# A change to a kernel

A Trainium2 kernel in raw Bass. Each change is traced through the code before it is run; then its result is given, and at the end why.

## The inputs

From the reference program:

~~~python
D_MODEL = 1024
BATCH = 1
SEQ = 512
DEPTH = 2
PLE_DIM = 256
HEAD_DIM = 64
SB_WIDTH = D_MODEL // 4
SB_HEADS = SB_WIDTH // HEAD_DIM
MLA_WIDTH = D_MODEL // 2
MLA_HEADS = MLA_WIDTH // HEAD_DIM
MLA_NOPE_DIM = 64
MLA_ROPE_DIM = 32
MLA_V_DIM = HEAD_DIM
MLA_Q_RANK = 384
MLA_KV_RANK = 256
CONV_WIDTH = D_MODEL // 4
CONV_K = 3
MIX_WIDTH = SB_WIDTH + MLA_WIDTH + CONV_WIDTH
IN_SIZES = (SB_WIDTH, SB_WIDTH, SB_WIDTH,
            MLA_Q_RANK, MLA_KV_RANK, MLA_ROPE_DIM,
            CONV_WIDTH, CONV_WIDTH, CONV_WIDTH)
IN_WIDTH = sum(IN_SIZES)
D_FF = 2816
Q_BLOCK = 128
ROPE_BASE = 10000.0
EPS = 1e-6
NEG_INF = -1e30
DEPTH_2 = 1
POOL_WINDOWS = (2, 4, 8, 16)
POOL_GROUPS = len(POOL_WINDOWS)
POOL_WIDTH = D_MODEL // 2
POOL_GROUP_DIM = POOL_WIDTH // POOL_GROUPS
RNN_WIDTH = D_MODEL
RNN_HEADS = 16
RNN_HEAD_DIM = RNN_WIDTH // RNN_HEADS
RNN_CONV = 4
LRU_C = 8.0
D_FF_2 = 3 * D_MODEL
FFN_CONV = 3
N_BRANCH = 2
RMS_EPS = 1e-6
IN_POOL = POOL_WIDTH
def setup_inputs(seed=0):
    out = dict(first_inputs(seed))
    for name, value in second_inputs(seed + 1).items():
        if name != "x":
            out[name + "_2"] = value
    return out
def setup_inputs(seed=0):
    import zlib
    import numpy as np
    out = dict(_drawn_inputs(seed))
    spreads = {}
    factors = {'g_mla_q': 7.43,
     'g_mla_kv': 4.621,
     'g_ffn2_post': 2.736,
     'g_ple_pre': 3.691,
     'g_mix_post_2': 2.882,
     'pool_scale_2': 3.359,
     'b_rg_gates_2': 50.554,
     'g_ffn_post_2': 3.14,
     'ffn_conv_b_2': 8.0,
     'g_ple_gate_2': 8.0,
     'g_ple_post_2': 6.029,
     'conv_b_2': 3.296}
    for name, (base, spread) in spreads.items():
        noise = np.random.default_rng([zlib.crc32(name.encode()), seed]).standard_normal(out[name].shape)
        drawn = base * np.exp(spread * noise) if base else spread * noise
        out[name] = __import__('jax').numpy.asarray(drawn.astype(out[name].dtype))
    for name, factor in factors.items():
        out[name] = (out[name] * factor).astype(out[name].dtype)
    return out
~~~

## The kernel

This version passes the check below. Parts that the changes do not touch are left out, as marked.

~~~python
from contextlib import ExitStack
import numpy as np
import concourse.bass as bass
from concourse import mybir
F32 = mybir.dt.float32
F32R = mybir.dt.float32r
I32 = mybir.dt.int32
ACT = mybir.ActivationFunctionType
ALU = mybir.AluOpType
AXX = mybir.AxisListType.X
P = 128
T = 512
TC = T // P
D = 1024
DC = D // P
LAYERS = 2
# ... lines 17 to 25 left out
ROPE = 32
QK = HD + ROPE
# ... lines 28 to 35 left out
HALF = T // 2
# ... lines 37 to 39 left out
    def done(self, *events):
        self.count += self.step
        for event in events:
            assert self.table.get(event, self.count) == self.count, event
            self.table[event] = self.count
        return self.handle, self.step
    def at(self, *event):
        return self.handle, self.table[event] if self.counted else 1
# ... lines 48 to 64 left out
STAGES = ("ffn", "mix", "ffn", "ple") * LAYERS + ("mix2", "ffn", "ple")
LAST = len(STAGES) - 1
# ... lines 67 to 70 left out
        self.a, self.units, self.place = a, [], {}
        for s, kind in enumerate(STAGES):
# ... lines 73 to 84 left out
        source = self.a[name][layer, first:first + k * P, col:col + width]
        return source.rearrange("(k p) n -> p k n", p=P), (k, width)
    def heads(self, name, layer, first, width, lo, hi):
        source = self.a[name][layer, first:first + P, :].rearrange("p (h c) -> p h c", c=width)
# ... lines 89 to 91 left out
        gate, up, down, width, shift = (
            ("w_up_2", "w_up_2", "w_down_2", FF2, FF2) if s > 8 else
            ("w1_gate", "w1_up", "w1_down", FF, 0) if s % 4 == 0 else ("w2_gate", "w2_up", "w2_down", FF, 0))
# ... lines 95 to 117 left out
        def gate(c):
            for kp in range(4):
                self.add((s, "gate", c, kp), self.rows("w_ple_gate" + tail, l, 2 * kp * P, 2, c * 512, 512))
        for part in ((lambda: gate(0), proj, lambda: gate(1)) if s == LAST else (proj, lambda: gate(0), lambda: gate(1))):
# ... lines 122 to 138 left out
        tile, before, last, ring = [], [], {}, 0
# ... lines 140 to 148 left out
def build_program(nc, a, consts_dram, out):
    with ExitStack() as ctx:
# ... lines 151 to 158 left out
        def at(name, shape, dt, offset):
            return nc.alloc_sbuf_tensor_at(name, shape, dt, offset=int(offset))
# ... lines 161 to 165 left out
        X = sb("X", [P, DC, T])
        HH = sb("HH", [P, DC, T], F32R)
        HL = sb("HL", [P, DC, T], F32R)
# ... lines 169 to 172 left out
        R = sb("R", [P, T])
        RP = sb("RP", [P, T])
        G = [sb(f"G{i}", [P, T]) for i in range(2)]
        U = [sb(f"U{i}", [P, T]) for i in range(2)]
# ... lines 177 to 186 left out
        ones = consts[:, P:2 * P]
# ... lines 188 to 191 left out
        inv_count = consts[:, 8 * P + 1:8 * P + 17]
        inv = consts[:, 8 * P:8 * P + 1]
# ... lines 194 to 201 stand in the diff
        HIDL = hid_tile("HIDL", [P, 24, T], 48, F32R)
        Y = hid_tile("Y", [P, DC, T], 0)
# ... lines 204 to 228 left out
        rows32 = slice(HD, HD + ROPE)
        PTOK = hid_tile("PTOK", [P, TC, PLE], 44)
        PTL = hid_tile("PTL", [P, 2, T], 44, F32R)
# ... lines 232 to 237 stand in the diff
            WL.append(hid_tile(f"WL{NSPLIT + i}", [P, UNIT], kb + 4, F32R))
        LX = hid_tile("LX", [P, DC, T], 0)
# ... lines 240 to 253 left out
        ps = [ctx.enter_context(nc.psum_tensor(f"ps{i}", [P, T], F32)) for i in range(8)]
# ... lines 255 to 257 left out
        pe = sem("s_tensor")
        act = sem("s_scalar")
        vec = sem("s_vector")
# ... lines 261 to 270 left out
        W = Weights(a)
        tile_of, before_in_tile = W.tiles()
        first_units = [W.first(s) for s in range(len(STAGES))]
# ... lines 274 to 280 left out
        for part in second_rows:
# ... lines 282 to 289 left out
        def pre_gain(s, n):
            if s > 7:
                return gain(("g_mix_pre", "g_ffn_pre", "g_ple_gate")[s - 8], s, n)
            return gain(("g_ffn1_pre", "g_mix_pre", "g_ffn2_pre", "g_ple_pre")[s % 4], s, n)
        def post_gain(s, n):
            if s > 7:
                return gain(("g_mix_post", "g_ffn_post", "g_ple_post")[s - 8], s, n)
            return gain(("g_ffn1_post", "g_mix_post", "g_ffn2_post", "g_ple_post")[s % 4], s, n)
        def col2(name, n):
            return par[:, cs[name] + n:cs[name] + n + 1]
        def groups(s):
# ... lines 301 to 329 stand in the diff
                e.wait_ge(*pe.at("unit", W[s - 1, "down", (11, 5, 9, 13)[tile_of[u] - NSPLIT]]))
            elif s and STAGES[s - 1] == "mix":
                e.wait_ge(*pe.at("unit", W[s - 1, "out", 0]))
            elif before_in_tile[u] is not None:
                e.wait_ge(*pe.at("unit", before_in_tile[u]))
        def split_high(e, u):
            n = W.size(u)
            e.wait_ge(*landed[u % NRAW].at(u))
            tiles_free(e, u)
            e.activation(WH[tile_of[u]][:, 0:n], raw[u % NRAW][:, 0:n], ACT.Copy).then_inc(*high.done((u,)))
        def split_low(e, u):
            n = W.size(u)
            e.wait_ge(*high.at(u))
            e.tensor_tensor(WL[tile_of[u]][:, 0:n], raw[u % NRAW][:, 0:n], WH[tile_of[u]][:, 0:n].bitcast(F32),
                            ALU.subtract).then_inc(*low.done((u,)))
# ... lines 345 to 428 left out
        def tensor_start(e):
            e.wait_ge(*identity_in.at("identity"))
            for h in range(2):
# ... lines 432 to 438 stand in the diff
                                           ident)
                    if n % 2:
                        last.then_inc(*pe.done(("x_turned", h, n // 2)))
                if h == 0:
# ... lines 443 to 465 stand in the diff
                e.wait_ge(*low.at(u))
                for i, bank in enumerate(banks):
                    for wait in free[i] if kp == 0 else ():
                        e.wait_ge(*wait)
                    for j in range(2):
                        kc = 2 * kp + j
                        if i == 0:
                            e.wait_ge(*vec.at("h_low", s, 1, kc))
# ... lines 474 to 481 left out
        def tensor_first_group(e, s, name, cols, free, between=None):
            units = first_units[s]
            for h in range(2):
                for kp, u in enumerate(units):
# ... lines 486 to 488 left out
                    for i in range(4):
# ... lines 490 to 492 left out
                        for j in range(2):
                            kc = 2 * kp + j
                            if i == 0:
                                e.wait_ge(*vec.at("h_low", s, h, kc))
# ... lines 497 to 502 left out
                        if s and h == 0 and kp == 1 and i == 1:
# ... lines 504 to 522 stand in the diff
                for wait in ready(k):
# ... lines 524 to 549 left out
        def tensor_last_rows(e, s, units, operand, ready, free):
# ... lines 551 to 553 left out
            for h in range(2):
                order = ([(k, b) for k in held for b in range(4)] + [(k, b) for b in range(4, DC) for k in held]
                         if h == 0 else [(k, b) for b in range(DC) for k in held])
                for k, b in order:
                    u = units[k]
                    if h == 0 and b == 0:
                        e.wait_ge(*low.at(u))
# ... lines 561 to 567 stand in the diff
                                wide_l[:, part(h)], False, k == nk - 1, h == 1)
# ... lines 569 to 575 left out
        def tensor_ffn(e, s):
            n_groups = groups(s)
            def cols(i, j):
                first = (i % 2) * 512 + j * 256 + (i // 2) * P
# ... lines 580 to 596 left out
        def tensor_embeddings(e, s, c, first_bank, free):
            u = W[s, "proj", c]
            e.wait_ge(*low.at(u))
            e.wait_ge(*vec.at("tokens_low", s, 1))
            for i in range(4):
                b = first_bank + i
                for wait in free[i]:
                    e.wait_ge(*wait)
                for j in range(2):
                    w = wide(i, j)
                    last = trio(e, ps[b][:], high_of(u)[:, w], low_of(u)[:, w], PTH[:, j, :], PTL[:, j, :],
                                j == 0, j == 1)
                last.then_inc(*pe.done(*[("embedding", s, 4 * c + i)] + ([("unit", u)] if i == 3 else [])))
                if c == 0 and i == 1 and s < LAST:
# ... lines 611 to 621 stand in the diff
            for h in range(2):
                for i in range(4):
                    b = 4 + i
                    if h:
                        e.wait_ge(*vec.at("gated", s, 0, b))
                    else:
                        e.wait_ge(*(act.at("x_scale", s) if b == 7 else act.at("embedding", s, b)))
# ... lines 629 to 641 left out
        def tensor_last(e, s):
            tensor_first_group(e, s, "gate", wide, rows_free(s - 1), lambda: tensor_tokens(e, s, 5, PTOK2))
            tensor_embeddings(e, s, 0, 4, [[act.at("y_scale", s - 1, 1)], [vec.at("tokens_low", s, 0)],
                                           [vec.at("tokens_low", s, 1)], [act.at("x_scale", s)]])
            tensor_embeddings(e, s, 1, 0, [[vec.at("gated", s, b)] for b in range(4)])
            for i in range(4):
                b = 4 + i
                e.wait_ge(*act.at("embedding", s, i))
                for kp in range(4):
# ... lines 651 to 653 left out
                    for j in range(2):
                        kc = 2 * kp + j
                        w = wide(i, j)
                        last = trio(e, ps[b][:], high_of(u)[:, w], low_of(u)[:, w], HH[:, kc, :], HL[:, kc, :],
                                    kc == 0, kc == DC - 1)
                    events = ([("gate", s, b)] if kp == 3 else []) + ([("unit", u)] if i == 3 else [])
# ... lines 660 to 666 stand in the diff
        def tensor_mix(e, s):
            def in_group(no, cols, banks, free, after=None):
                tensor_group(e, s, f"in{no}", [W[s, "in", no, kp] for kp in range(4)], cols, banks, free, after)
            def narrow(i, j):
                return slice(j * 256 + i * P, j * 256 + i * P + P)
            def with_rope(i, j):
                first = j * 512 + (i * P if i < 3 else 320)
# ... lines 674 to 821 left out
        def tensor_mix2(e, s):
# ... lines 823 to 842 left out
            def pair(n):
                return lambda: [gates(n), gates(n + 1)]
# ... lines 845 to 863 left out
        def tensor_store(e):
            for half in range(2):
                for t in range(TC):
# ... lines 867 to 872 left out
                    last.then_inc(*pe.done(("out", half, t)))
        def ln_exp_table(e):
            e.preload_act_table_set("natural_log_exp_and_others")
        def inverse_root(e, dst, source, width, *event):
# ... lines 877 to 947 stand in the diff
                {"ffn": scalar_ffn, "mix": scalar_mix, "mix2": scalar_mix2, "ple": scalar_last if s == LAST else scalar_ple}[kind](e, s)
            for t in range(TC):
                e.wait_ge(*pe.at("out", 0, t))
                e.activation(otok[:, t, 0:512], ps[t][:], ACT.Copy).then_inc(*act.done(("out", 0, t)))
        def scalar_start(e):
            copies = []
            first = 0
            for name, k in layer_rows:
                source = a[name] if len(a[name].shape) == 3 else a[name].rearrange("l (a n) -> l a n", a=1)
                copies.append((ptile[first:first + k, 0:LAYERS, :], source.rearrange("l a (r p) -> (a r) l p", p=P)))
                first += k
            for i, part_rows in enumerate(second_rows):
                first = 0
                for name, k in part_rows:
                    source = a[name][0]
                    source = (source.rearrange("(a r p) -> (a r) p", a=1, p=P) if len(source.shape) == 1
                              else source.rearrange("a (r p) -> (a r) p", p=P))
                    copies.append((ptile[first:first + k, LAYERS + i, :], source))
                    first += k
            for n, (target, source) in enumerate(copies):
                last = n == len(copies) - 1
                e.dma_start(target, source).then_inc(*params_in.done(("params",) if last else ("param", n)))
# ... lines 970 to 987 stand in the diff
                e.activation(table[:], table[:], ACT.Sin).then_inc(*act.done((name,)))
            e.wait_ge(*consts_in.at("consts"))
            for i, c0 in enumerate((0, 5 * P, 6 * P)):
                e.activation(masks[:, i, :], consts[:, c0:c0 + P], ACT.Copy).then_inc(*act.done(("masks", i)))
# ... lines 992 to 1024 left out
        def scalar_sigmoid(e, s, n, columns, event):
            e.wait_ge(*vec.at("gated", *event[1:]))
            e.activation(Y[:, n, columns], Y[:, n, columns], ACT.Sigmoid).then_inc(*act.done(event))
        def scalar_ple(e, s):
# ... lines 1029 to 1034 left out
            for n in range(4):
                scalar_sigmoid(e, s, n, slice(0, T), ("gate", s, n))
            split_high(e, rest[2])
            split_high(e, rest[3])
# ... lines 1039 to 1054 stand in the diff
            scalar_tokens(e, s, 5)
            scalar_x_scale(e, s)
            for kp in range(2):
                split_high(e, W[s, "gate", 1, kp])
            for c in range(2):
                for n in range(4 * c, 4 * c + 4):
                    e.wait_ge(*pe.at("embedding", s, n))
                    e.activation(E[:, n, :], ps[(4 + n) % 8][:], ACT.Copy).then_inc(*act.done(("embedding", s, n)))
# ... lines 1063 to 1070 left out
        def scalar_mix(e, s):
# ... lines 1072 to 1105 left out
            for b in range(2):
                e.wait_ge(*pe.at("q_nope", s, b))
                for q in range(2):
                    e.activation(QM[0:HD, 2 * b + q, :], ps[b][q * HD:(q + 1) * HD, :], ACT.Copy,
                                 scale=QK ** -0.5).then_inc(*act.done(("q_nope", s, b) if q else ("q_nope", s, b, 0)))
# ... lines 1111 to 1253 left out
        def stt(e, o, in0, scalar, in1, op0, op1):
            return e.scalar_tensor_tensor(out=o, in0=in0, scalar=scalar, in1=in1, op0=op0, op1=op1)
# ... lines 1256 to 1262 left out
        def vector_start(e):
            e.memset(eps[:], EPS)
            e.memset(tiny[:], 1e-37)
# ... lines 1266 to 1272 stand in the diff
            for i, w in enumerate(widths):
                e.wait_ge(*pe.at("params", i))
                e.tensor_copy(par[:, first:first + w], ps[i][:, 0:w]).then_inc(*vec.done(("param", i)))
                first += w
            e.wait_ge(*vec.at("param", len(widths) - 1))
            for l in range(LAYERS):
                for name in ("g_ffn1_post", "g_ffn2_post"):
                    c = l * widths[0] + cp[name]
# ... lines 1281 to 1301 stand in the diff
            e.wait_ge(*consts_in.at("consts"))
            e.wait_ge(*vec.at("angle", 0))
            e.tensor_scalar(ang[:], ang[:], inv, None, ALU.mult).then_inc(*vec.done(("angle",)))
            for name, t, quarter in (("sin", sinT, 0.0), ("cos", cosT, 0.25)):
                e.wait_ge(*(vec.at("angle") if name == "sin" else vec.at("sin")))
                e.tensor_scalar(turns[:], ang[:], 1.0 / TWO_PI, quarter, ALU.mult, ALU.add).then_inc(*vec.done((name, 0)))
                e.wait_ge(*vec.at(name, 0))
                e.tensor_scalar(turns[:], turns[:], MAGIC, MAGIC, ALU.add, ALU.subtract).then_inc(*vec.done((name, 1)))
                e.wait_ge(*vec.at(name, 1))
                stt(e, t[:], turns[:], -C1, ang[:], ALU.mult, ALU.add).then_inc(*vec.done((name, 2)))
                for i, c in enumerate((-C2, -C3)):
                    e.wait_ge(*vec.at(name, 2 + i))
                    stt(e, t[:], turns[:], c, t[:], ALU.mult, ALU.add).then_inc(*vec.done((name, 3 + i)))
                e.wait_ge(*vec.at(name, 4))
# ... lines 1316 to 1365 stand in the diff
                e.tensor_tensor(PTL[:, c, :], ps[bank + c][:], PTH[:, c, :].bitcast(F32), ALU.subtract
                                ).then_inc(*vec.done(("tokens_low", s, c)))
        def scaled(e, o, bank, s, *event):
            return e.tensor_tensor(o, ps[bank][:], R[:], ALU.mult).then_inc(*vec.done(event))
# ... lines 1370 to 1424 left out
        def vector_gate(e, s, n, columns, *event):
            e.wait_ge(*pe.at("gate", *event))
            e.tensor_tensor(Y[:, n, columns], ps[n][:, columns], R[:, columns], ALU.mult).then_inc(*vec.done(
                ("gated", *event)))
        def vector_gated(e, s, n, columns, gate, *events):
            e.wait_ge(*act.at("gate", *gate))
            e.tensor_tensor(Y[:, n, columns], Y[:, n, columns], E[:, n, columns], ALU.mult).then_inc(*vec.done(*events))
        def vector_ple(e, s):
# ... lines 1433 to 1437 left out
            e.wait_ge(*act.at("x_scale", s))
            for n in range(4):
                vector_gate(e, s, n, slice(0, T), s, n)
            split_low(e, rest[2])
            for n in range(4):
                vector_gated(e, s, n, slice(0, T), (s, n), ("y", s, 0, n), ("y", s, 1, n))
# ... lines 1444 to 1455 stand in the diff
            vector_tokens(e, s, 5)
            split_low(e, W[s, "gate", 1, 0])
            e.wait_ge(*act.at("x_scale", s))
            for n in range(4):
# ... lines 1460 to 1468 stand in the diff
            for n in range(DC):
                if n >= 4:
                    vector_gate(e, s, n, slice(0, T), s, n)
                vector_gated(e, s, n, slice(0, T), (s, n), ("y", s, n))
                e.wait_ge(*vec.at("y", s, n))
                e.tensor_tensor(X[:, n, :], X[:, n, :], Y[:, n, :], ALU.add).then_inc(*vec.done(("x_out", n)))
        def vector_mix(e, s):
# ... lines 1476 to 1506 left out
            for c in range(5):
                g, scale = ((gain("g_mla_q", s, c), RP) if c < 3 else (gain("g_mla_kv", s, c - 3), U[1]))
# ... lines 1509 to 1609 left out
            def turned(n):
                hd, i, b = n // TC, n % TC, n % 2
                e.wait_ge(*pe.at("turned", s, n))
                if hd > 1:
                    e.wait_ge(*pe.at("lat_values", s, hd - 2))
                e.tensor_copy(PT[hd % 2][:, 0:i + 1, i * P:(i + 1) * P],
                              ps[2 + b][:, 0:(i + 1) * P].rearrange("p (j c) -> p j c", j=i + 1)
                              ).then_inc(*vec.done(("turned", s, n)))
# ... lines 1618 to 1640 left out
        def vector_mix2(e, s):
# ... lines 1642 to 1776 left out
            fetch(3)
# ... lines 1778 to 1809 stand in the diff
            e.wait_ge(*act.at("latent_square", s, 2))
            e.wait_ge(*pool.at("q_pair", s))
            e.tensor_tensor(CS[:, 0, :], CS[:, 0, :], CS[:, 2, :], ALU.add).then_inc(*pool.done(("q_squares", s)))
            e.wait_ge(*act.at("latent_square", s, 4))
            e.tensor_tensor(CS[:, 3, :], CS[:, 3, :], CS[:, 4, :], ALU.add).then_inc(*pool.done(("kv_squares", s)))
            for m in range(ROUNDS):
                j, b = key_tile(m), m % 2
                if 0 < j < TC - 1:
                    rest = slice((j + 1) * P, T)
                    e.wait_ge(*vec.at("sb_running", s, m))
                    e.wait_ge(*pe.at("sb_sum", s, m - 1))
                    if m > 1 and 0 < key_tile(m - 1) < TC - 1:
                        e.wait_ge(*pool.at("sb_running", s, m - 1))
                    e.tensor_tensor(SS[b][:, rest], SS[1 - b][:, rest], SP[b][:, rest], ALU.add
                                    ).then_inc(*pool.done(("sb_running", s, m)))
# ... lines 1825 to 1882 left out
    half = ROPE // 2
# ... lines 1884 to 1906 left out
~~~

## The check

Each version is built for the chip and then run in the instruction-level simulator with its race detector on. The run must end, and the outputs must be finite and agree with the reference within bounds. A version can fail by a data race, a semaphore race, a deadlock, NaN or inf, wrong values, a read of memory that it has not written, or a refusal by the build. The simulator fills memory that was never written with NaN and refuses most reads of bytes that still belong to an earlier tile.

## Change 1, to the kernel above

~~~diff
--- before.py
+++ after.py
@@ -194,8 +194,6 @@
         identr, mask_sb, mask_mla = masks[:, 0, :], masks[:, 1, :], masks[:, 2, :]
         cosT = at("cosT", [P, T], F32, rope_at)
         sinT = at("sinT", [P, T], F32, rope_at + 2 * KB)
-        SQ = [G[i // 2][:, i % 2 * HALF:(i % 2 + 1) * HALF] for i in range(4)]
-        ACC = {"y": U[0], "x": U[1]}
         def hid_tile(name, shape, kb, dt=F32):
             return at(name, shape, dt, hid_at + kb * KB)
         HIDH = hid_tile("HIDH", [P, 24, T], 0, F32R)
@@ -232,6 +230,10 @@
         PTH = hid_tile("PTH", [P, 2, T], 92, F32R)
         PTOK2 = hid_tile("PTOK2", [P, TC, PLE], 76)
         E = hid_tile("E", [P, DC, T], 28)
+        SQY = [hid_tile(f"SQY{i}", [P, HALF], 24 + i) for i in range(2)]
+        SQX = [U[1], hid_tile("SQX", [P, T], 26)]
+        TOTAL_Y = [U[0][:, h * HALF:(h + 1) * HALF] for h in range(2)]
+        TOTAL_X = [G[0], G[1]]
         ES = hid_tile("ES", [P, DC, T], 76)
         for i, kb in enumerate((16, 52, 60, 68)):
             WH.append(hid_tile(f"WH{NSPLIT + i}", [P, UNIT], kb, F32R))
@@ -301,29 +303,21 @@
             return (FF2 if s > 8 else FF) // 256
         def part(h):
             return slice(h * HALF, (h + 1) * HALF)
-        def turn_steps(s):
-            if STAGES[s] == "ple":
-                return (("g", 4), ("y", 4), ("x", 0), ("x", 1), ("g", 5), ("x", 2), ("y", 5), ("x", 3), ("g", 6),
-                        ("x", 4), ("y", 6), ("x", 5), ("g", 7), ("x", 6), ("y", 7), ("x", 7))
-            steps = [("y", 0), ("y", 1)]
-            for n in range(DC):
-                steps += [("y", n + 2)] * (n + 2 < DC) + [("x", n)]
-            return steps
-        def square_order(s):
-            order = []
-            if s and STAGES[s - 1] == "ple":
-                order += [("y", s - 1, h, n) for h in range(2) for n in range(4)]
-                order += [("y", s - 1, 0, n) for n in range(4, DC)]
-            elif s:
-                order += [("y", s - 1, 0, n) for n in range(DC)]
-            if s:
-                order += [("x", s, 0, n) if kind == "x" else ("y", s - 1, 1, n)
-                          for kind, n in turn_steps(s - 1) if kind != "g"]
-            else:
-                order += [("x", 0, 0, n) for n in range(DC)]
-            return order + [("x", s, 1, n) for n in range(DC)]
-        squares = [q for s in range(len(STAGES)) for q in square_order(s)]
-        square_place = {q: i for i, q in enumerate(squares)}
+        def pair(tile, m, h):
+            return tile[:, 2 * m:2 * m + 2, part(h)]
+        def two(tile):
+            return tile[:].rearrange("p (c t) -> p c t", c=2)
+        def y_squares():
+            for s in range(LAST):
+                if STAGES[s] == "ple":
+                    order = [(h, n) for first in (0, 4) for h in range(2) for n in range(first, first + 4)]
+                else:
+                    order = [(h, n) for h in range(2) for n in range(DC)]
+                yield from ((s, h, n) for h, n in order if n)
+        y_order = list(y_squares())
+        y_place = {q: i for i, q in enumerate(y_order)}
+        def y_at(s, h, n):
+            return (vec if STAGES[s] == "ple" else act).at("y", s, h, n)
         def tiles_free(e, u):
             s = next((s for s in range(1, len(STAGES)) if u in first_units[s]), None)
             if s and STAGES[s - 1] == "ffn":
@@ -432,7 +426,7 @@
                 e.wait_ge(*x_in[h].at("x", 2 * h + 1))
                 for n in range(DC):
                     if h and n % 2 == 0:
-                        e.wait_ge(*vec.at("x", 0, 0, n + 1))
+                        e.wait_ge(*vec.at("x", 0, 0, n // 2))
                     for t in range(2):
                         first = n % 2 * HALF + t * P
                         last = e.transpose(ps[4 + n // 2][:, first:first + P], xtok[:, 2 * h + t, n * P:(n + 1) * P],
@@ -443,23 +437,24 @@
                     e.wait_ge(*params_in.at("params"))
                     for i, w in enumerate(widths):
                         e.transpose(ps[i][:, 0:w], ptile[0:w, i, :], ident[0:w, 0:w]).then_inc(*pe.done(("params", i)))
-        def tensor_squares(e, q, o, h=None):
-            kind, s = q
-            columns = slice(0, T) if h is None else part(h)
-            for half in (0, 1) if h is None else (h,):
-                e.wait_ge(*pool.at("sum", kind, s, half, DC - 1))
-            e.matmul(o, ones, ACC[kind][:, columns], start=True, stop=True).then_inc(*pe.done(
-                ("squares", q) if h is None else ("squares", q, h)))
+        def tensor_x_squares(e, s, h):
+            e.wait_ge(*vec.at("x_sum", s, h))
+            e.matmul(ps[7][:, part(h)], ones, TOTAL_X[h][:, part(0)], start=True, stop=True).then_inc(*pe.done(
+                ("x_squares", s, h)))
+        def tensor_y_squares(e, s, h, bank):
+            e.wait_ge(*vec.at("y_sum", s, h, DC - 1))
+            e.matmul(ps[bank][:, part(0)], ones, TOTAL_Y[h], start=True, stop=True).then_inc(*pe.done(
+                ("y_squares", s, h)))
         def tensor_first_squares(e, s):
             if STAGES[s] == "ple":
                 for b in range(4):
                     e.wait_ge(*vec.at("gated", s, b))
             else:
-                e.wait_ge(*vec.at("y", s, 1, 0))
-            tensor_squares(e, ("y", s), ps[0][:, part(0)], 0)
+                e.wait_ge(*y_at(s, 1, 0))
+            tensor_y_squares(e, s, 0, 0)
         def tensor_second_squares(e, s, bank):
-            e.wait_ge(*vec.at("gated" if STAGES[s] == "ple" else "y", s, 1, bank))
-            tensor_squares(e, ("y", s), ps[bank][:, part(0)], 1)
+            e.wait_ge(*(vec.at("gated", s, 1, bank) if STAGES[s] == "ple" else y_at(s, 1, bank)))
+            tensor_y_squares(e, s, 1, bank)
         def tensor_group(e, s, name, units, cols, banks, free, after=None):
             for kp, u in enumerate(units):
                 wh, wl = high_of(u), low_of(u)
@@ -504,19 +499,19 @@
                             tensor_second_squares(e, s - 1, 4)
                     if h and kp == 2:
                         e.wait_ge(*act.at("x_scale", s, 0))
-                        tensor_squares(e, ("x", s), ps[7][:, part(1)], 1)
+                        tensor_x_squares(e, s, 1)
                 if h == 0:
-                    if s:
-                        e.wait_ge(*vec.at("gated" if STAGES[s - 1] == "ple" else "y", s - 1, 1, 7))
+                    if s == 0:
+                        e.wait_ge(*vec.at("x", 0, 1, 3))
                     else:
-                        e.wait_ge(*vec.at("x", 0, 1, 7))
-                    tensor_squares(e, ("x", s), ps[7][:, part(0)], 0)
+                        e.wait_ge(*(vec.at("gated", s - 1, 1, 7) if STAGES[s - 1] == "ple" else y_at(s - 1, 1, 7)))
+                    tensor_x_squares(e, s, 0)
                     if between:
                         between()
         def rows_free(s):
             if STAGES[s] == "ple":
                 return [[act.at("y_scale", s, 0)]] + [[vec.at("gated", s, b)] for b in range(1, 4)]
-            return [[act.at("y_scale", s, 0)]] + [[vec.at("y", s, 1, b)] for b in range(1, 4)]
+            return [[act.at("y_scale", s, 0)]] + [[y_at(s, 1, b)] for b in range(1, 4)]
         def tensor_first_rows(e, units, operand, ready, free):
             for k, u in enumerate(units[:-NSPLIT]):
                 e.wait_ge(*low.at(u))
@@ -561,7 +556,7 @@
                         for wait in ready(k):
                             e.wait_ge(*wait)
                     if h and k == held[0]:
-                        e.wait_ge(*vec.at("y", s, 0, b))
+                        e.wait_ge(*y_at(s, 0, b))
                     c = slice(b * P, (b + 1) * P)
                     wide_h, wide_l = operand(k)
                     last = trio(e, ps[b][:, part(h)], high_of(u)[:, c], low_of(u)[:, c], wide_h[:, part(h)],
@@ -611,11 +606,12 @@
                     tensor_second_squares(e, s - 1, 7)
         def tensor_ple(e, s):
             tensor_embeddings(e, s, 0, 0, rows_free(s - 1))
-            tensor_embeddings(e, s, 1, 4, [[vec.at("y", s - 1, 1, b)] for b in range(4, 7)] +
+            tensor_embeddings(e, s, 1, 4, [[y_at(s - 1, 1, b)] for b in range(4, 7)] +
                               [[act.at("y_scale", s - 1, 1)]])
             def both_squares():
                 e.wait_ge(*act.at("embedding", s, 7))
-                tensor_squares(e, ("x", s), ps[7][:])
+                for h in range(2):
+                    tensor_x_squares(e, s, h)
             tensor_group(e, s, "gate", [W[s, "gate", 0, kp] for kp in range(4)], wide, range(4),
                          [[act.at("embedding", s, b)] for b in range(4)], {2: both_squares})
             units = [W[s, "gate", 1, kp] for kp in range(4)]
@@ -660,7 +656,7 @@
                     if events:
                         last.then_inc(*pe.done(*events))
                 if i == 1:
-                    e.wait_ge(*pool.at("embedding_sum"))
+                    e.wait_ge(*vec.at("embedding_sum", DC - 1))
                     e.wait_ge(*act.at("embedding", s, 4))
                     e.matmul(ps[0][:], ones, ES[:, 0, :], start=True, stop=True).then_inc(*pe.done(
                         ("embedding_squares",)))
@@ -877,71 +873,72 @@
             e.activation(dst, source, ACT.Ln, bias=eps[:, 0:1], scale=1.0 / width).then_inc(*act.done((*event, "ln")))
             e.wait_ge(*act.at(*event, "ln"))
             e.activation(dst, dst, ACT.Exp, scale=-0.5).then_inc(*act.done(event))
-        def scalar_square(e, kind, s, h, n, source):
-            i = square_place[kind, s, h, n]
-            if i >= 4:
-                k_, s_, h_, n_ = squares[i - 4]
-                e.wait_ge(*pool.at("sum", k_, s_, h_, max(1, n_)))
-            e.activation(SQ[i % 4], source, ACT.Square).then_inc(*act.done(("square", kind, s, h, n)))
         def scalar_x_scale(e, s):
-            if STAGES[s] == "ple" and s < LAST:
-                e.wait_ge(*pe.at("squares", ("x", s)))
-                inverse_root(e, R[:], ps[7][:], D, "x_scale", s)
-                return
             for h in range(2):
-                e.wait_ge(*pe.at("squares", ("x", s), h))
+                e.wait_ge(*pe.at("x_squares", s, h))
                 inverse_root(e, R[:, part(h)], ps[7][:, part(h)], D, *(("x_scale", s) if h else ("x_scale", s, 0)))
         def scalar_y_scale(e, s, h, bank):
-            e.wait_ge(*pe.at("squares", ("y", s), h))
+            e.wait_ge(*pe.at("y_squares", s, h))
             inverse_root(e, RP[:, part(h)], ps[bank][:, part(0)], D, "y_scale", s, h)
+        def scalar_y_square(e, s, h, n, source):
+            target = TOTAL_Y[h]
+            if n:
+                i = y_place[s, h, n]
+                target = SQY[i % 2][:]
+                if i >= 2:
+                    e.wait_ge(*vec.at("y_sum", *y_order[i - 2]))
+            e.activation(target, source, ACT.Square).then_inc(*act.done(("y_square", s, h, n)))
+        def scalar_products(e, s, h, n):
+            e.wait_ge(*pe.at("y", s, h, n))
+            scalar_y_square(e, s, h, n, ps[n][:, part(h)])
+            e.activation(Y[:, n, part(h)], ps[n][:, part(h)], ACT.Copy, scale=post_gain(s, n)).then_inc(*act.done(
+                ("y", s, h, n)))
+        def scalar_input(e, s, h, m):
+            e.wait_ge(*vec.at("x", s, h, m))
+            for n in (2 * m, 2 * m + 1):
+                e.activation(HH[:, n, part(h)], X[:, n, part(h)], ACT.Copy, scale=pre_gain(s, n)).then_inc(*act.done(
+                    ("h_high", s, h, n)))
+            if m >= 2:
+                if m == 3 or h == 1:
+                    e.wait_ge(*vec.at("x_pairs", s, h, m - 2) if m == 3 else vec.at("x_pairs", s, 0, 2))
+            elif m == 1 and h:
+                e.wait_ge(*vec.at("x_pairs", s, 0, 3))
+            e.activation(two(TOTAL_X[h] if m == 0 else SQX[m % 2]), pair(X, m, h), ACT.Square).then_inc(*act.done(
+                ("x_square", s, h, m)))
         def scalar_end(e, s):
             ln_exp_table(e)
             for u in first_units[s + 1]:
                 split_high(e, u)
             for n in range(DC):
-                e.wait_ge(*pe.at("y", s, 0, n))
-                scalar_square(e, "y", s, 0, n, ps[n][:, part(0)])
-            scalar_turn(e, s)
-        def scalar_high(e, s, h, n):
-            e.wait_ge(*vec.at("x", s, h, n))
-            e.activation(HH[:, n, part(h)], X[:, n, part(h)], ACT.Copy, scale=pre_gain(s, n)).then_inc(*act.done(
-                ("h_high", s, h, n)))
-        def scalar_input(e, s, h, n):
-            scalar_high(e, s, h, n)
-            scalar_square(e, "x", s, h, n, X[:, n, part(h)])
-        def scalar_turn(e, s):
-            to_ple = STAGES[s + 1] == "ple" and s + 1 < LAST
-            def embedding(b):
-                e.wait_ge(*pe.at("embedding", s + 1, b))
-                e.activation(E[:, b, :], ps[b][:], ACT.Copy).then_inc(*act.done(("embedding", s + 1, b)))
-            for kind, n in turn_steps(s):
-                if kind == "g":
-                    scalar_sigmoid(e, s, n, part(1), ("gate", s, 1, n))
-                elif kind == "y" and STAGES[s] == "ple":
-                    e.wait_ge(*vec.at("y", s, 1, n))
-                    scalar_square(e, "y", s, 1, n, Y[:, n, part(1)])
-                elif kind == "y":
-                    e.wait_ge(*pe.at("y", s, 1, n))
-                    scalar_square(e, "y", s, 1, n, ps[n][:, part(1)])
-                else:
-                    if n == 0:
-                        if STAGES[s] == "ple":
-                            ln_exp_table(e)
-                        scalar_y_scale(e, s, 0, 0)
-                    scalar_input(e, s + 1, 0, n)
-            if to_ple:
-                embedding(0)
-                embedding(1)
-            if STAGES[s] == "ple":
-                ln_exp_table(e)
-            scalar_y_scale(e, s, 1, 7 if to_ple else 4)
-            if to_ple:
-                embedding(2)
-                embedding(3)
-            for n in range(DC):
-                scalar_input(e, s + 1, 1, n)
-                if to_ple and n < 4:
-                    embedding(4 + n)
+                scalar_products(e, s, 0, n)
+            scalar_products(e, s, 1, 0)
+            scalar_products(e, s, 1, 1)
+            scalar_y_scale(e, s, 0, 0)
+            scalar_products(e, s, 1, 2)
+            scalar_input(e, s + 1, 0, 0)
+            scalar_products(e, s, 1, 3)
+            scalar_products(e, s, 1, 4)
+            scalar_input(e, s + 1, 0, 1)
+            for n in (5, 6, 7):
+                scalar_products(e, s, 1, n)
+            scalar_input(e, s + 1, 0, 2)
+            scalar_input(e, s + 1, 0, 3)
+            if STAGES[s + 1] == "ple" and s + 1 < LAST:
+                scalar_embeddings(e, s + 1, 0, 1)
+                scalar_y_scale(e, s, 1, 7)
+                scalar_embeddings(e, s + 1, 2, 3)
+                for m in range(4):
+                    scalar_input(e, s + 1, 1, m)
+                    if m < 2:
+                        scalar_embeddings(e, s + 1, 4 + 2 * m, 5 + 2 * m)
+            else:
+                scalar_y_scale(e, s, 1, 4)
+                for m in range(4):
+                    scalar_input(e, s + 1, 1, m)
+        def scalar_embeddings(e, s, *banks):
+            for b in banks:
+                e.wait_ge(*pe.at("embedding", s, b))
+                e.activation(E[:, b, :], ps[b][:], ACT.Copy).then_inc(*act.done(("embedding", s, b)))
         def scalar_program(e):
             scalar_start(e)
             for s, kind in enumerate(STAGES):
@@ -970,18 +967,10 @@
             ln_exp_table(e)
             units = first_units[0]
             e.wait_ge(*vec.at("params"))
-            split_high(e, units[0])
-            for n in range(4):
-                scalar_input(e, 0, 0, n)
-            split_high(e, units[1])
-            for n in range(4, DC):
-                scalar_input(e, 0, 0, n)
-            split_high(e, units[2])
-            for n in range(4):
-                scalar_input(e, 0, 1, n)
-            split_high(e, units[3])
-            for n in range(4, DC):
-                scalar_input(e, 0, 1, n)
+            for i, u in enumerate(units):
+                split_high(e, u)
+                for m in (i % 2 * 2, i % 2 * 2 + 1):
+                    scalar_input(e, 0, i // 2, m)
         def scalar_tables(e):
             for name, table in (("sin", sinT), ("cos", cosT)):
                 e.wait_ge(*vec.at(name))
@@ -1039,16 +1028,34 @@
             for h in range(2):
                 for n in range(4):
                     e.wait_ge(*vec.at("y", s, h, n))
-                    scalar_square(e, "y", s, h, n, Y[:, n, part(h)])
+                    scalar_y_square(e, s, h, n, Y[:, n, part(h)])
             for u in first_units[s + 1]:
                 split_high(e, u)
-            for n in range(4, DC + 1):
-                if n < DC:
-                    scalar_sigmoid(e, s, n, part(0), ("gate", s, 0, n))
-                if n > 4:
-                    e.wait_ge(*vec.at("y", s, 0, n - 1))
-                    scalar_square(e, "y", s, 0, n - 1, Y[:, n - 1, part(0)])
-            scalar_turn(e, s)
+            def gate(h, n):
+                scalar_sigmoid(e, s, n, part(h), ("gate", s, h, n))
+            def square(h, n):
+                e.wait_ge(*vec.at("y", s, h, n))
+                scalar_y_square(e, s, h, n, Y[:, n, part(h)])
+            gate(0, 4)
+            for n in range(5, DC):
+                gate(0, n)
+                square(0, n - 1)
+            square(0, 7)
+            gate(1, 4)
+            square(1, 4)
+            ln_exp_table(e)
+            scalar_y_scale(e, s, 0, 0)
+            for m in range(3):
+                scalar_input(e, s + 1, 0, m)
+                if m:
+                    square(1, 4 + m)
+                gate(1, 5 + m)
+            scalar_input(e, s + 1, 0, 3)
+            square(1, 7)
+            ln_exp_table(e)
+            scalar_y_scale(e, s, 1, 4)
+            for m in range(4):
+                scalar_input(e, s + 1, 1, m)
         def scalar_last(e, s):
             for c in range(2):
                 split_high(e, W[s, "proj", c])
@@ -1266,7 +1273,7 @@
             def turned(h, m):
                 e.wait_ge(*pe.at("x_turned", h, m))
                 e.tensor_copy(X[:, 2 * m:2 * m + 2, part(h)], ps[4 + m][:].rearrange("p (c t) -> p c t", c=2)
-                              ).then_inc(*vec.done(("x", 0, h, 2 * m), ("x", 0, h, 2 * m + 1)))
+                              ).then_inc(*vec.done(("x", 0, h, m)))
             for m in range(4):
                 turned(0, m)
             first = 0
@@ -1281,21 +1288,15 @@
                     last = e.tensor_scalar(par[:, c:c + 8], par[:, c:c + 8], 0.5, None, ALU.mult)
             last.then_inc(*vec.done(("params",)))
             e.wait_ge(*vec.at("params"))
-            units = first_units[0]
-            split_low(e, units[0])
-            for n in range(4):
-                vector_low(e, 0, 0, n)
-            split_low(e, units[1])
-            for n in range(4, DC):
-                vector_low(e, 0, 0, n)
-            for m in range(4):
-                turned(1, m)
-            split_low(e, units[2])
-            for n in range(4):
-                vector_low(e, 0, 1, n)
-            split_low(e, units[3])
-            for n in range(4, DC):
-                vector_low(e, 0, 1, n)
+            for i, u in enumerate(first_units[0]):
+                h = i // 2
+                if i == 2:
+                    for m in range(4):
+                        turned(1, m)
+                split_low(e, u)
+                for m in (i % 2 * 2, i % 2 * 2 + 1):
+                    vector_low(e, 0, h, m)
+                    vector_x_sum(e, 0, h, m)
         def vector_tables(e):
             e.wait_ge(*pos_in.at("positions"))
             e.tensor_copy(ang[:], posi[:]).then_inc(*vec.done(("angle", 0)))
@@ -1316,50 +1317,65 @@
                 e.tensor_scalar(t[:], t[:], quarter * TWO_PI, 3.1415925, ALU.add, ALU.min).then_inc(*vec.done((name, 5)))
                 e.wait_ge(*vec.at(name, 5))
                 e.tensor_scalar(t[:], t[:], -3.1415925, None, ALU.max).then_inc(*vec.done((name,)))
-        def vector_low(e, s, h, n):
-            e.wait_ge(*act.at("h_high", s, h, n))
-            stt(e, HL[:, n, part(h)], X[:, n, part(h)], pre_gain(s, n), HH[:, n, part(h)].bitcast(F32), ALU.mult,
-                ALU.subtract).then_inc(*vec.done(("h_low", s, h, n)))
-        def vector_update(e, s, h, n):
-            if n == 0:
+        def vector_low(e, s, h, m):
+            for n in (2 * m, 2 * m + 1):
+                e.wait_ge(*act.at("h_high", s, h, n))
+                stt(e, HL[:, n, part(h)], X[:, n, part(h)], pre_gain(s, n), HH[:, n, part(h)].bitcast(F32), ALU.mult,
+                    ALU.subtract).then_inc(*vec.done(("h_low", s, h, n)))
+        def vector_x_sum(e, s, h, m):
+            total = TOTAL_X[h]
+            e.wait_ge(*act.at("x_square", s, h, m))
+            if m:
+                if m > 1:
+                    e.wait_ge(*vec.at("x_pairs", s, h, m - 1))
+                e.tensor_tensor(total[:], total[:], SQX[m % 2][:], ALU.add).then_inc(*vec.done(("x_pairs", s, h, m)))
+            if m == 3:
+                e.wait_ge(*vec.at("x_pairs", s, h, 3))
+                e.tensor_tensor(total[:, part(0)], total[:, part(0)], total[:, part(1)], ALU.add).then_inc(*vec.done(
+                    ("x_sum", s, h)))
+        def vector_y_sum(e, s, h, n):
+            e.wait_ge(*act.at("y_square", s, h, n))
+            if n > 1:
+                e.wait_ge(*vec.at("y_sum", s, h, n - 1))
+            e.tensor_tensor(TOTAL_Y[h], TOTAL_Y[h], SQY[y_place[s, h, n] % 2][:], ALU.add).then_inc(*vec.done(
+                ("y_sum", s, h, n)))
+        def vector_update(e, s, h, m):
+            if m == 0:
                 e.wait_ge(*act.at("y_scale", s, h))
-            y = Y[:, n, part(h)]
             if STAGES[s] == "ple":
-                e.wait_ge(*vec.at("y", s, h, n))
-                scaled_y = stt(e, y, y, post_gain(s, n), RP[:, part(h)], ALU.mult, ALU.mult)
+                for n in (2 * m, 2 * m + 1):
+                    e.wait_ge(*vec.at("y", s, h, n))
+                    y = Y[:, n, part(h)]
+                    last = stt(e, y, y, post_gain(s, n), RP[:, part(h)], ALU.mult, ALU.mult)
             else:
-                e.wait_ge(*vec.at("y", s, h, n))
-                scaled_y = e.tensor_tensor(y, y, RP[:, part(h)], ALU.mult)
-            scaled_y.then_inc(*vec.done(("y_scaled", s, h, n)))
-            if n >= 2:
-                vector_low(e, s + 1, h, n - 2)
-            e.wait_ge(*vec.at("y_scaled", s, h, n))
-            e.tensor_tensor(X[:, n, part(h)], X[:, n, part(h)], y, ALU.add).then_inc(*vec.done(("x", s + 1, h, n)))
-            if n == DC - 1:
-                vector_low(e, s + 1, h, n - 1)
-                vector_low(e, s + 1, h, n)
-        def vector_products(e, s, h, n):
-            e.wait_ge(*act.at("square", "y", s, h, n))
-            e.tensor_scalar(Y[:, n, part(h)], ps[n][:, part(h)], post_gain(s, n), None, ALU.mult
-                            ).then_inc(*vec.done(("y", s, h, n)))
+                e.wait_ge(*act.at("y", s, h, 2 * m + 1))
+                last = e.tensor_tensor(pair(Y, m, h), pair(Y, m, h),
+                                       RP[:, part(h)].unsqueeze(1).to_broadcast([P, 2, HALF]), ALU.mult)
+            last.then_inc(*vec.done(("y_scaled", s, h, m)))
+            if m:
+                vector_low(e, s + 1, h, m - 1)
+            e.wait_ge(*vec.at("y_scaled", s, h, m))
+            e.tensor_tensor(pair(X, m, h), pair(X, m, h), pair(Y, m, h), ALU.add).then_inc(*vec.done(("x", s + 1, h, m)))
+            if m:
+                vector_x_sum(e, s + 1, h, m - 1)
+        def vector_updated(e, s, h):
+            vector_low(e, s + 1, h, 3)
+            vector_x_sum(e, s + 1, h, 3)
         def vector_end(e, s):
             for u in first_units[s + 1]:
                 split_low(e, u)
-            for n in range(DC):
-                vector_products(e, s, 0, n)
-            vector_turn(e, s)
-        def vector_turn(e, s):
-            for kind, n in turn_steps(s):
-                if kind == "g":
-                    vector_gate(e, s, n, part(1), s, 1, n)
-                elif kind == "y" and STAGES[s] == "ple":
-                    vector_gated(e, s, n, part(1), (s, 1, n), ("y", s, 1, n))
-                elif kind == "y":
-                    vector_products(e, s, 1, n)
-                else:
-                    vector_update(e, s, 0, n)
-            for n in range(DC):
-                vector_update(e, s, 1, n)
+            for n in range(1, DC):
+                vector_y_sum(e, s, 0, n)
+            vector_y_sum(e, s, 1, 1)
+            for m in range(4):
+                vector_update(e, s, 0, m)
+                if m < 3:
+                    vector_y_sum(e, s, 1, 2 * m + 2)
+                    vector_y_sum(e, s, 1, 2 * m + 3)
+            vector_updated(e, s, 0)
+            for m in range(4):
+                vector_update(e, s, 1, m)
+            vector_updated(e, s, 1)
         def vector_tokens(e, s, bank):
             for c in range(2):
                 e.wait_ge(*act.at("tokens_high", s, c))
@@ -1444,12 +1460,37 @@
             split_low(e, rest[3])
             for u in first_units[s + 1]:
                 split_low(e, u)
-            for n in range(4, DC + 1):
-                if n < DC:
-                    vector_gate(e, s, n, part(0), s, 0, n)
-                if n > 4:
-                    vector_gated(e, s, n - 1, part(0), (s, 0, n - 1), ("y", s, 0, n - 1))
-            vector_turn(e, s)
+            for h in range(2):
+                for n in range(1, 4):
+                    vector_y_sum(e, s, h, n)
+            def gate(h, n):
+                vector_gate(e, s, n, part(h), s, h, n)
+            def gated(h, n):
+                vector_gated(e, s, n, part(h), (s, h, n), ("y", s, h, n))
+            gate(0, 4)
+            for n in range(5, DC):
+                gate(0, n)
+                gated(0, n - 1)
+                if n > 5:
+                    vector_y_sum(e, s, 0, n - 2)
+            gated(0, 7)
+            vector_y_sum(e, s, 0, 6)
+            vector_y_sum(e, s, 0, 7)
+            gate(1, 4)
+            gated(1, 4)
+            for m in range(3):
+                vector_update(e, s, 0, m)
+                if m:
+                    gated(1, 4 + m)
+                gate(1, 5 + m)
+                vector_y_sum(e, s, 1, 4 + m)
+            gated(1, 7)
+            vector_update(e, s, 0, 3)
+            vector_y_sum(e, s, 1, 7)
+            vector_updated(e, s, 0)
+            for m in range(4):
+                vector_update(e, s, 1, m)
+            vector_updated(e, s, 1)
         def vector_last(e, s):
             for c in range(2):
                 split_low(e, W[s, "proj", c])
@@ -1460,9 +1501,14 @@
                 vector_gate(e, s, n, slice(0, T), s, n)
             for kp in range(1, 4):
                 split_low(e, W[s, "gate", 1, kp])
+            e.wait_ge(*act.at("embedding_square", 0))
+            for n in range(1, DC):
+                e.wait_ge(*act.at("embedding_square", n))
+                if n > 1:
+                    e.wait_ge(*vec.at("embedding_sum", n - 1))
+                e.tensor_tensor(ES[:, 0, :], ES[:, 0, :], ES[:, n, :], ALU.add).then_inc(*vec.done(("embedding_sum", n)))
             e.wait_ge(*act.at("embedding_scale"))
             for n in range(DC):
-                e.wait_ge(*act.at("embedding_square", n))
                 last = stt(e, E[:, n, :], E[:, n, :], post_gain(s, n), U[1][:], ALU.mult, ALU.mult)
             last.then_inc(*vec.done(("embedding_scaled",)))
             e.wait_ge(*vec.at("embedding_scaled"))
@@ -1778,32 +1824,14 @@
             fetch(4)
             assert not ahead
             vector_end(e, s)
-        def gpsimd_sum(e, kind, s, h, n):
-            if n == 0:
-                return
-            e.wait_ge(*act.at("square", kind, s, h, n))
-            total = ACC[kind][:, part(h)]
-            if n > 1:
-                e.wait_ge(*pool.at("sum", kind, s, h, n - 1))
-            e.tensor_tensor(total, SQ[square_place[kind, s, h, 0] % 4] if n == 1 else total,
-                            SQ[square_place[kind, s, h, n] % 4], ALU.add).then_inc(*pool.done(("sum", kind, s, h, n)))
         def gpsimd_program(e):
             for s, kind in enumerate(STAGES):
+                if kind == "mix":
+                    gpsimd_mix(e, s)
                 if kind == "mix2":
                     e.wait_ge(*pe.at("embedding", s - 1, 7))
                     e.memset(bd[:], 0.0).then_inc(*pool.done(("bd_zero",)))
-                for q in square_order(s):
-                    gpsimd_sum(e, *q)
-                if kind == "mix":
-                    gpsimd_mix(e, s)
-                if kind == "mix2":
                     gpsimd_mix2(e, s)
-            for n in range(1, DC):
-                e.wait_ge(*act.at("embedding_square", n))
-                if n > 1:
-                    e.wait_ge(*pool.at("embedding_sum", n - 1))
-                e.tensor_tensor(ES[:, 0, :], ES[:, 0, :], ES[:, n, :], ALU.add).then_inc(*pool.done(
-                    ("embedding_sum",) if n == DC - 1 else ("embedding_sum", n)))
         def gpsimd_mix(e, s):
             e.wait_ge(*act.at("latent_square", s, 1))
             e.tensor_tensor(CS[:, 0, :], CS[:, 0, :], CS[:, 1, :], ALU.add).then_inc(*pool.done(("q_pair", s)))
~~~

### Trace

1. The diff in order.
 - Tiles: SQ and ACC go. SQY0/SQY1 (1 KiB each, hid 24 and 25), SQX (hid 26 to 28, with U[1]), TOTAL_Y (halves of U[0]) and TOTAL_X (G[0], G[1]) come.
 - Helpers: `turn_steps` and `square_order` are replaced by `pair`, `two`, `y_order`, `y_place`, `y_at`.
 - `tensor_start`: x events count chunk pairs.
 - Tensor squares: x in bank 7, y in bank 0, 4 or 7; totals are now gated by vec.
 - First group, rows, `tensor_ple`: waits renamed; `both_squares` becomes two half matmuls into ps[7].
 - Last stage: "embedding_sum" moves to vec.
 - Scalar: Y products move here, with new square, input, end and start routines.
 - `scalar_ple`, `vector_ple`: turn bodies written out.
 - Vector: new low, x_sum, y_sum and update; the embedding sum is added.
 - GpSimd: sums removed; mix and mix2 remain.

2. Space and aliasing. HIDH chunks are 2 KiB each, so hid 24 to 28 is chunks 12 and 13. E starts at 28, Y ends at 16, and the split tile at 16 ends at 24. In an ffn, groups(s)*2 gives 22 or 24 chunks. Chunks 12 and 13 precede the held last ones if NSPLIT is 4, as the four tiles suggest. Squares wait on `pe.at("y", s, h, n)`. The Trainium skill's TensorE page says matmuls complete in program order, so the readers of chunks 12 and 13 are finished. What mix keeps at 24 to 28 is left out.

3. Operands. `two(G[h])` is [P, 2, 256] and `pair(X, m, h)` is [P, 2, 256], so the shapes match. The broadcast RP has a zero step in the middle dimension only. ACT reading ps[n] and writing Y with a [P, 1] scale is legal. No GpSimd operand is in PSUM. These close.

4. Can x squares overwrite SQX early? For h=0, m=1 writes SQX[1], m=2 writes U[1], and m=3 waits for x_pairs(0,1) before SQX[1]. For h=1, m=1 waits for x_pairs(0,3), m=2 for x_pairs(0,2), m=3 for x_pairs(1,1). Each wait names the last reader of its slot. TOTAL_X[h] is rewritten only after ACT has waited for the previous stage's x_squares. Closed.

5. Does `scalar_end` interlock with `vector_end`? In `y_order`, (1,3) waits for y_sum(1,1), which the vector queue issues before its updates. (1,4) waits for y_sum(1,2), issued after update(0,0); that update needs y_scale 0, which ACT issued before products(1,2). (1,7) waits for y_sum(1,5), issued after update(0,1), whose low(0) needs only input(0,0). Update 3 needs h_high of pair 2 from input(0,2), which waits only for x 2. No cycle.

6. Start. `turned(1, m)` precedes the i=2 unit on vec, and PE waits for x(0,0,n//2) before reusing its bank. ACT input(1,1) waits for x_pairs(0,0,3), issued in the i=1 trip. Closed.

7. `tensor_ple`, `both_squares`: x_squares(s,0) and x_squares(s,1) go back to back into columns 0 to 255 and 256 to 511 of bank 7. ACT's first `inverse_root` waits only for `pe.at("x_squares", s, 0)`. `tensor_first_group` instead has `e.wait_ge(*act.at("x_scale", s, 0))` before its second half. Does anything here order ACT's read of bank 7 with the second matmul? `tensor_x_squares` adds only `vec.at("x_sum", s, h)`. The Trainium skill's PSUM page says a TensorE write and a ScalarE read of one bank and quadrant collide even on disjoint columns. The `scalar_ple` lines before the gates are left out, so a further wait there cannot be excluded. This is a possible overlap and stays open.

8. `scalar_ple`, first squares at s=3. The y order for a ple stage begins (0,1), (0,2), (0,3), (1,1), (1,2), (1,3), then (0,4) onwards. Let (0,1) have place k.
 - (0,0) writes TOTAL_Y[0] with no slot wait.
 - (0,1) and (0,2) wait for the last two sums of stage 2, which are finished.
 - (0,3) has place k+2, so `e.wait_ge(*vec.at("y_sum", *y_order[i - 2]))` waits for y_sum(3,0,1).

9. Where does vec issue y_sum(3,0,1)? `vector_ple` prints `split_low(e, rest[3])`, then `for u in first_units[s + 1]: split_low(e, u)`, and only then `for n in range(1, 4): vector_y_sum(e, s, h, n)`. Each `split_low` opens with `e.wait_ge(*high.at(u))`.

10. Where is high for first_units[4] raised? `scalar_ple` prints the loop over h and n with `scalar_y_square`, and after it `for u in first_units[s + 1]: split_high(e, u)`. So ACT holds at square (0,3) before the first of these split_high calls. Vec holds at split_low of first_units[4][0] before y_sum(3,0,1). Could another place supply either event? `high.done((u,))` is raised by `split_high` on this in-order ACT queue, and the y_sum is raised only by `vector_y_sum`. `Weights.add` gives those units to stage 4, and the earlier calls cover rest[2] and rest[3]. The wait is circular. The old code let GpSimd do the sums, so its square wait did not pass through the vector queue.

11. Does the rest of the ple turn add anything? From gate(0,4) on, square(0,6) waits for y_sum(0,4), issued on vec in trip n=6, and square(1,6) waits for y_sum(1,4), issued in trip m=0. Those fit, but they are never reached. In the last stage, "embedding_sum" n=1..7 waits for each square in turn, and PE waits for the seventh, so it closes. GpSimd loses only its sums.

12. Weighing. The cycle of steps 8 to 10 rests wholly on printed lines and holds on every schedule at the first ple stage: ACT waits for a sum that vec queues behind a split needing ACT's later output. The bank 7 overlap of step 7 comes slightly earlier in that stage, but it depends on timing and on left-out scalar lines. The run is expected to stop in stage 3 with ACT and vec waiting on each other.

Verdict before the run: it deadlocks (chance of passing: 3 in 100).

### Result

The version failed with a data race.

~~~text
PsumBankConflict: PSUM bank conflict (core 0): Activation READ(ps7) and the earlier PE WRITE(ps7) both use PSUM bank 7, partitions 0-31, and nothing orders them: the earlier instruction is PE instruction #4929 and engine Activation is only synchronized with PE instructions through #4928.
Prior Instruction I-16918 :  PE Matmult wait:S[s_vector]>=635 out=[dt.float32@ps7_set+256:[[512, 128], [1, 256]]] in=[dt.float32@G1_65_set:[[512, 128], [1, 256]], dt.float32@consts_68_set+128:[[1041, 128], [1, 128]]] start_tensor_calc=True stop_tensor_calc=True tile_size=(128, 128) tile_position=(0, 0)  update:S[s_tensor]++1
Current Instruction I-2890 : ACT Activation wait:S[s_tensor]>=453 out=[dt.float32@R_62_set:[[512, 128], [1, 256]]] in=[dt.float32@ps7_set:[[512, 128], [1, 256]], dt.float32@eps_70_set:[[1, 128], [1, 1]], 0.0009765625, 0] func=ActivationFunctionType.Ln  update:S[s_scalar]++1
~~~

## Trying a fix

Step 7: PE #4929 squares G1 into ps7 columns 256 onward; ACT's Ln wait, s_tensor 453, covers only #4928. ACT must wait for both; PE need not stall. Steps 8 to 10 stand behind it: vec must issue the first sums before `first_units` splits.

~~~diff
--- before.py
+++ after.py
@@ -875,4 +875,6 @@
             e.activation(dst, dst, ACT.Exp, scale=-0.5).then_inc(*act.done(event))
         def scalar_x_scale(e, s):
+            if STAGES[s] == "ple" and s < LAST:
+                e.wait_ge(*pe.at("x_squares", s, 1))
             for h in range(2):
                 e.wait_ge(*pe.at("x_squares", s, h))
@@ -1459,9 +1461,9 @@
                 vector_gated(e, s, n, slice(0, T), (s, n), ("y", s, 0, n), ("y", s, 1, n))
             split_low(e, rest[3])
-            for u in first_units[s + 1]:
-                split_low(e, u)
             for h in range(2):
                 for n in range(1, 4):
                     vector_y_sum(e, s, h, n)
+            for u in first_units[s + 1]:
+                split_low(e, u)
             def gate(h, n):
                 vector_gate(e, s, n, part(h), s, h, n)
~~~

ACT now reads bank 7 only after both matmuls, which need nothing from ACT's scale. Vec's six sums now meet ACT's squares in order, so both reach the next splits; the later square and gate trips close by hand. The remaining risk is in left-out lines: mix2's tiles at hid 24 to 28, and GpSimd, whose `memset` of `bd` and mix work are no longer held behind its sums. A pass is more likely than not. Chance of passing: 72 in 100.

The patched version passed the check.

The pass confirms that the two hunks together build and agree with the reference; the patched version was not run on a chip. The added wait cures the bank conflict by ordering ACT's first read after both matmuls. PE #4929 does not square `G1`, as the try put it: `G1` already holds sums of squares that ACT made, and the matmul with `ones` adds them over the partitions. It gives up reading half 0 before the half 1 matmul ends, and only in inner ple stages. No run tested the moved `vector_y_sum` loop alone. The forecast's worry about mix2 and GpSimd rested on left-out lines and did not come true.

## Why change 1 failed

The rule, from the Trainium skill's PSUM page, goes by bank and quadrant, so disjoint columns do not help. Before the change one `tensor_squares(e, ("x", s), ps[7][:])` wrote the whole bank and ACT waited for it. For the cycle, two in-order queues deadlock when each holds its event behind a wait for the other's; GpSimd's sums kept vec's splits out of it. On a chip, an overlap would raise `PSUM_COLLISION` and mostly return wrong data.

The trace in hindsight. Step 7 found the exact pair but called it a "possible overlap". Step 12 said that it "depends on timing" and ranked the deadlock above it. The assumption was that a certain hang beats an unordered pair. The race detector needs only a missing order, and `scalar_x_scale` is printed with its single wait. The pair also comes first: vec waits for `act.at("x_scale", s)` before its first `vector_gate`, and ACT's `scalar_sigmoid` needs "gated", so the read precedes the squares where ACT would block.

Step 7 also left room for a wait in unprinted scalar lines. That was fair on the printed code; the message shows that no wait there ordered the pair.

The cycle of steps 8 to 10 follows from the printed queues, but the failing run stopped before showing it. The patched version does not have it: `vector_y_sum` for n=1 to 3 now precedes `split_low` of `first_units[s + 1]`.

To carry over. When one full-bank PSUM matmul is split into two half-bank matmuls, check that the first half's reader on another engine is ordered against the second matmul. The same check applies to any two accesses by different engines to one bank and quadrant, whichever columns they touch. Rank such an unordered pair ahead of a deadlock that lies later in the same queues.
